# A change to a kernel

A Trainium2 kernel in raw Bass. Each change is traced through the code before it is run; then its result is given, and at the end why.

## The inputs

From the reference program:

~~~python
D_MODEL = 2048
BATCH = 1
SEQ = 256
DEPTH = 2
N_MIXERS = 2
N_RET_LAYERS = (DEPTH + 1) // 2
N_GDN_LAYERS = DEPTH // 2
N_MEM = 256
MIX_WIDTH = 2 * D_MODEL
TOK_WIDTH = 3 * MIX_WIDTH // 4
MEM_WIDTH = MIX_WIDTH - TOK_WIDTH
QK_HEAD_DIM = 128
N_QK_HEADS = TOK_WIDTH // 256
QK_WIDTH = N_QK_HEADS * QK_HEAD_DIM
RET_V_HEAD_DIM = TOK_WIDTH // N_QK_HEADS
GDN_V_HEAD_DIM = 128
N_GDN_V_HEADS = TOK_WIDTH // GDN_V_HEAD_DIM
GDN_GQA = N_GDN_V_HEADS // N_QK_HEADS
MEM_HEADS = 4
MEM_HEAD_DIM = MEM_WIDTH // MEM_HEADS
CONV_WIDTH = 4
CHUNK = 64
ROPE_BASE = 10000.0
CONV_CH = 2 * QK_WIDTH + TOK_WIDTH
RET_COLS = CONV_CH + MEM_WIDTH + MIX_WIDTH
GDN_COLS = RET_COLS + 2 * N_GDN_V_HEADS
DEEPNORM_ALPHA = (2.0 * DEPTH) ** 0.25
DEEPNORM_BETA = (8.0 * DEPTH) ** -0.25
LN_EPS = 1e-5
NORM_EPS = 1e-6
DEPTH_2 = 1
MIX_WIDTH_2 = D_MODEL
POOL_WIDTH = MIX_WIDTH_2 // 2
POOL_WINDOWS = (2, 4, 8, 16)
POOL_GROUP = POOL_WIDTH // len(POOL_WINDOWS)
HGRN_HEAD_DIM = 128
def setup_inputs(seed=0):
    out = dict(first_inputs(seed))
    for name, value in second_inputs(seed + 1).items():
        if name != "x":
            out[name + "_2"] = value
    return out
def setup_inputs(seed=0):
    import zlib
    import numpy as np
    out = dict(_drawn_inputs(seed))
    spreads = {}
    factors = {'ret_norm_g': 8.0,
     'gdn_norm_g': 21.652,
     'pool_b_2': 5.017,
     'mem': 3.738,
     'w_mem_kv': 3.703}
    for name, (base, spread) in spreads.items():
        noise = np.random.default_rng([zlib.crc32(name.encode()), seed]).standard_normal(out[name].shape)
        drawn = base * np.exp(spread * noise) if base else spread * noise
        out[name] = jnp.asarray(drawn.astype(out[name].dtype))
    for name, factor in factors.items():
        out[name] = (out[name] * factor).astype(out[name].dtype)
    return out
~~~

## The kernel

This version passes the check below. Parts that the changes do not touch are left out, as marked.

~~~python
import math
from contextlib import ExitStack
import numpy as np
import concourse.bass as bass
from concourse import mybir
P = 128
SEQ, D = 256, 2048
TT = SEQ // P
MIX = 2 * D
TOK = 3 * MIX // 4
MEMW = MIX - TOK
QKW = TOK // 2
CONV = 2 * QKW + TOK
NVH = TOK // P
# ... lines 15 to 17 left out
GROUPS = TOK // COL
MGROUPS = MEMW // COL
BR = GROUPS + MGROUPS
# ... lines 21 to 24 left out
FF = 4 * D
FFG = FF // COL
W2IN = 1024 + 4 * 1024
LEVELS = [2 ** i for i in range(7)]
# ... lines 29 to 35 left out
C_FREQ = C_LV + 7 * P
C_MAIN = C_FREQ + 64
# ... lines 38 to 53 left out
        at = C_DEC + h * 2 * P
# ... lines 55 to 58 left out
        at = C_POOL + n * 3 * P
# ... lines 60 to 91 left out
def fill(phase, step, g=0):
    for bank in range(4):
        before = 0
        for name, rounds, steps in PHASES:
# ... lines 96 to 105 left out
U_GDN = U_KV1 + 4
# ... lines 107 to 109 left out
U_MLP = U_P0 + 6
UNITS = U_MLP + 2 * FFG
# ... lines 112 to 114 left out
W_GDN = W_KV1 + 4
W_ATT1 = W_GDN + 3 * GROUPS
W_HG = W_ATT1 + 4
W_MLP = W_HG + 10
B_L1, B_HG, B_MLP = BR, 2 * BR, 2 * BR + 4
def build(nc, x_in, mem_in, pos_in, w_ret, ret_g, w_gdn, conv_w, a_log, dt_bias, gdn_g, w_kv, w_out,
# ... lines 121 to 125 left out
    with ExitStack() as ctx:
# ... lines 127 to 137 left out
        x_sb = sb("x_sb", TT * D)
        kv = sb("kv", 2 * 8 * SEQ)
        mk, mv, y_sb = kv[:, 0:8 * SEQ], kv[:, 8 * SEQ:], kv[:, :]
        cst = sb("cst", C_MAIN)
# ... lines 142 to 144 left out
        gates = sb("gates", 6 * TT * NVH)
        eps_sb, lb, pos_sb = sb("eps_sb", 2), sb("lb", 16), sb("pos_sb", TT, i32)
        n0, n1 = sb("n0", 1024), sb("n1", 1024)
        zs, br = sb("zs", 1024), sb("br", 1024)
# ... lines 149 to 164 left out
        wide_taken = sem("wide_taken")
# ... lines 166 to 169 left out
        mem_loaded = [sem(f"mem_loaded{c}") for c in range(4)]
# ... lines 171 to 179 left out
        def _(sp):
            def load(m, j, first, second):
                if not (isinstance(m, int) and m == 0):
                    sp.wait_ge(lo_ready, 8 * m + 2 * j - 6)
                view = raw[j][:, :].rearrange("p (k c) -> p k c", k=KB)
                for dst, src in ((first[0](view), first[1]), (second[0](view), second[1])):
                    sp.dma_start(dst, src.rearrange("(k p) c -> p k c", p=P)).then_inc(raw_loaded[j], 16)
            def wide(m, w, col):
                for j in range(4):
                    load(m, j,
                         (lambda v: v[:, 0:2, :], w[COL * j:COL * j + 256, ds(col, COL)]),
                         (lambda v: v[:, 2:4, :], w[COL * j + 256:COL * j + COL, ds(col, COL)]))
# ... lines 192 to 196 left out
                         (lambda v: v[:, :, 256:512], w[rows, ds(QKW + 256 * g, 256)]))
            def tall(m, w, row):
                for j in range(4):
                    for_cols = slice(COL * j, COL * (j + 1))
# ... lines 201 to 206 stand in the diff
            def layer(m, w, wo):
                wide_qk(m, w, 0)
                wide(m + 1, w, 2 * QKW)
                wide(m + 2, w, CONV + MEMW)
                with sp.Fori(1, GROUPS) as g:
                    at = 4 * g + (m - 1)
                    wide_qk(at, w, g)
                    wide(at + 1, w, 2 * QKW + COL * g)
                    wide(at + 2, w, CONV + MEMW + COL * g)
                    tall(at + 3, wo, COL * (g - 1))
                m += 3 + 4 * (GROUPS - 1)
                for g in range(MGROUPS):
                    wide(m, w, CONV + COL * g)
                    wide(m + 1, w, CONV + MEMW + TOK + COL * g)
                    tall(m + 2, wo, COL * (GROUPS + g - 1))
                    m += 3
                tall(m, wo, COL * (BR - 1))
# ... lines 224 to 241 left out
            for c in range(4):
                for t in range(TT):
                    sp.wait_ge(s["out_ready"], 2 * c + t + 1)
                    at = t * D + c * COL
                    sp.dma_start(out[0, t * P:(t + 1) * P, c * COL:(c + 1) * COL], x_sb[:, at:at + COL]).then_inc(s["stored"], 16)
            sp.wait_ge(s["stored"], 16 * 8)
# ... lines 248 to 259 left out
        def _(pe):
# ... lines 261 to 278 left out
            def wide(m, pair, taken, added, between=None):
                if not (isinstance(taken, int) and taken == 0):
                    pe.wait_ge(wide_taken, 2 * taken)
                if not (isinstance(added, int) and added <= 0):
                    pe.wait_ge(out_added, 2 * added)
                for j in range(4):
                    sub(m, j, a_hi, a_lo, 4 * j, pair, j == 0, j == 3, between)
# ... lines 286 to 288 left out
            def tall(m, b, pair, taken, parts, between=None, added=None, after_tall=False):
                operand, first = (b_hi, b_lo), 0
                if parts[0] == "pool":
                    pe.wait_ge(s["pool_in"], parts[1] + 1)
                    operand, first = (a_hi, a_lo), KB * parts[1]
                else:
                    in_place(parts[0], "ba", parts[1])
                    in_place(parts[0], "bb", parts[1])
                pe.wait_ge(wide_taken, 2 * taken - 2)
                if added is not None:
                    pe.wait_ge(out_added, 2 * added)
                for j in range(4):
                    if j == 1:
                        pe.wait_ge(wide_taken, 2 * taken)
                    if after_tall or j >= 2:
                        pe.wait_ge(out_added, 2 * (4 * b + j - 1))
                    sub(m, j, *operand, first, (pair + j) % 2, True, True, between)
# ... lines 306 to 325 left out
            def turn_mem(phase, layer):
                for c in range(4):
                    pe.wait_ge(mem_loaded[c], 16 * (layer + 1))
# ... lines 329 to 332 left out
            def branch(phase, g, b):
                pe.wait_ge(s["branch_ready"], b + 1)
                turn_natural(phase, ("ba", "bb"), g, br)
            def kv_units(phase, m, w, turned, added, first=None):
                a_in_place(turned)
                def keys(c):
                    def between(j):
                        if j == 1:
                            pe.wait_ge(wide_taken, 2 * (w + c + 1))
                            turn_natural(phase, (f"k{c}a", f"k{c}b"), 0, n0)
# ... lines 343 to 358 left out
            def ret_out(g):
                pe.wait_ge(wide_taken, 2 * (W_RET + 3 * g + 2))
# ... lines 361 to 368 left out
            def gdn_gates():
                pe.wait_ge(s["ab_lo"], 1)
                dst, done = take("gates", "ab")
                n = 2 * NVH
                for t in range(TT):
                    for k in range(16):
                        at = k * SEQ + t * P
                        h, l = a_hi[:, at:at + P], a_lo[:, at:at + P]
                        w_h, w_l = (w[:, k * n:(k + 1) * n] for w in (b_hi, b_lo))
                        pe.matmul(dst[:, t * n:(t + 1) * n], l, w_h, start=k == 0, stop=False)
# ... lines 379 to 384 stand in the diff
                    pe.matmul(dst[:, 0:n], lhs, gates[:, 0:n], start=True, stop=True).then_inc(done, 1)
            def head(t, buf, hh):
                return buf[:, t * COL + hh * P:t * COL + (hh + 1) * P]
            def gdn_qk(g):
                pe.wait_ge(wide_taken, 2 * (W_GDN + 3 * g + 1))
                turn_natural("gdn", ("q", "k"), g, n0)
# ... lines 391 to 433 left out
            def gdn_level_n(g, n):
                size, last = LEVELS[n], n == len(LEVELS) - 1
                for t in range(TT):
                    in_place("gdn", f"p{size}_{t}", g)
                    dst, done = take("gdn", f"n{size}_{t}", g)
                    def half(ap, side):
                        return ap.rearrange("p (n two s) -> p n two s", two=2, s=size)[:, :, side, :]
# ... lines 441 to 447 left out
            def gdn_v(g):
                pe.wait_ge(wide_taken, 2 * (W_GDN + 3 * g + 2))
# ... lines 450 to 485 left out
            def att_q(phase, g, w):
                pe.wait_ge(wide_taken, 2 * (w + 1))
# ... lines 488 to 516 left out
            def layer(m, w, b0, steps, phase, att):
                def body(g, pair, first=False):
                    at = m if first else 4 * g + (m - 1)
                    wq = w + 3 * g
                    b = b0 + g - 1
                    def in_v(q):
                        if not first:
                            steps(g - 1, 40 + q)
                        steps(g, 8 + q)
                    def in_z(q):
                        steps(g - 1, 48 + q)
                        steps(g, 16 + q)
                    def in_first_z(q):
# ... lines 530 to 536 stand in the diff
                        wide(at, pair, wq - 1, 4 * b - 1, lambda q: steps(g - 1, 32 + q))
                        wide(at + 1, 1 - pair, wq, 4 * b, in_v)
                        wide(at + 2, pair, wq + 1, 0, in_z)
                        tall(at + 3, b, 1 - pair, wq + 3, (phase, g - 1), lambda q: steps(g, 24 + q))
# ... lines 541 to 547 left out
                for g in range(MGROUPS):
# ... lines 549 to 554 left out
                    def in_z(q):
                        if g == 0:
                            steps(GROUPS - 1, 40 + q)
                        if g == 0 and q == 7:
                            steps(GROUPS - 1, 48)
                        if q == 3:
                            att_q(att, g, w + 2 * g)
                        if q == 7:
                            att_scores(att, g)
                    def in_out(q):
                        if q == 3:
# ... lines 566 to 576 stand in the diff
                    ret_qk(g)
                if q == 15:
                    ret_scores(g)
                if q == 19:
                    ret_out(g)
                if q == 37:
                    branch("ret", g, g)
            def gdn_steps(g, q):
# ... lines 585 to 604 left out
            def hgrn_turn(g, n):
                pe.wait_ge(wide_taken, 2 * (W_HG + 4 * g + 1 + n))
# ... lines 607 to 631 left out
            def hgrn_out(g):
                pe.wait_ge(wide_taken, 2 * (W_HG + 4 * g + 3))
# ... lines 634 to 644 left out
            def pool_bands(g):
                src = (n0, n1)[g]
                pe.wait_ge(wide_taken, 2 * (W_HG + 8 + g + 1))
# ... lines 648 to 681 left out
            pe.wait_ge(s["consts_loaded"], 16)
            pe.wait_ge(s["x_loaded"], 16)
# ... lines 684 to 705 left out
            def beside(n):
                def between(q):
                    for g in range(2):
                        hgrn_steps(g, 8 * (n - 2 - 4 * g) + q)
# ... lines 710 to 721 left out
            for n in range(8):
                wide(U_HG + n, n % 2, w + max(n - 1, 0), 4 * B_HG, beside(n))
            wide(U_P0, 0, w + 7, 4 * B_HG, beside(8))
            tall(U_P0 + 1, B_HG, 1, w + 9, ("hgrn", 0), beside(9))
            wide(U_P0 + 2, 1, w + 9, 4 * B_HG + 3, in_p1)
            tall(U_P0 + 3, B_HG + 1, 0, w + 10, ("hgrn", 1), in_o1, added=4 * B_HG + 4)
            tall(U_P0 + 4, B_HG + 2, 0, w + 10, ("pool", 0), after_tall=True)
# ... lines 729 to 745 stand in the diff
            def half(m, q):
                j = q // 2
                if q % 2 == 0:
                    act.wait_ge(raw_loaded[j], 32 * m + 32)
                if not (isinstance(m, int) and 8 * m + q < 4):
                    act.wait_ge(sub_used, 8 * m + q - 3)
                act.activation(whi[q % 4][:, :], raw[j][:, (q % 2) * HALF:(q % 2 + 1) * HALF], ACT.Copy).then_inc(hi_ready, 1)
            def hi(m, j):
                half(m, 2 * j)
                half(m, 2 * j + 1)
            def unit(m, between=None, first=0):
                for q in range(2 * first, 8):
                    half(m, q)
                    if between:
# ... lines 760 to 765 stand in the diff
            def wide_out(m, pair, func, dst, norm=None):
                act.wait_ge(sub_used, 8 * m + 8)
                for t in range(TT):
                    scale = 1.0 if norm is None else inverse_rms(norm)[:, t:t + 1]
                    act.activation(dst(t), acc[pair][t][:, :], func, scale=scale).then_inc(wide_taken, 1)
            def gate(n):
                return gates[:, n * TT * NVH:(n + 1) * TT * NVH].rearrange("p (t c) -> p t c", t=TT)
            def tiles(buf):
                return lambda t: buf[:, t * COL:(t + 1) * COL]
            def full(phase, step, g=0):
                b, n = fill(phase, step, g)
                act.wait_ge(filled[b], n)
                return bank[b], emptied[b]
# ... lines 779 to 794 left out
            def b_parts(phase, g, used, scale=None):
                if used is not None:
                    act.wait_ge(sub_used, 8 * used)
                for n, step in enumerate(("ba", "bb")):
                    b, _ = full(phase, step, g)
                    if scale is None:
                        op = act.activation(b_hi[:, n * COL:(n + 1) * COL], b[:, :], ACT.Copy)
                    else:
                        for k in range(2):
                            at = n * COL + k * SEQ
                            op = act.activation(b_hi[:, at:at + SEQ], b[:, k * SEQ:(k + 1) * SEQ], ACT.Copy,
                                                scale=scale(2 * n + k))
                    op.then_inc(b_hi_in, 1)
            def mem_load(layer, c):
                src = mem_in[0][:, c * COL:(c + 1) * COL].rearrange("(t p) c -> p t c", p=P)
                dst = (n1, n0, cv, sq)[c][:, :].rearrange("p (t c) -> p t c", t=TT)
                act.dma_start(dst, src).then_inc(mem_loaded[c], 16)
            def mem_parts(phase, used):
                if used:
                    act.wait_ge(sub_used, 8 * used)
                for f in range(8):
                    b, _ = full(phase, f"f{f}")
                    act.activation(a_hi[:, f * COL:(f + 1) * COL], b[:, :], ACT.Copy).then_inc(a_hi_in, 1)
            def kv_slots(phase, m, middle=lambda: None):
                def k_out(c, n):
                    def between(j):
                        if j == 0:
                            wide_out(m + n, n % 2, ACT.Copy, tiles(n0))
                        if j == 2:
                            for i, step in enumerate("ab"):
                                at = (4 * c + 2 * i) * SEQ
                                copy_out(phase, f"k{c}{step}", 0, mk[:, at:at + COL])
# ... lines 827 to 830 left out
                unit(m + 1, k_out(0, 0))
                middle()
                unit(m + 2, k_out(1, 1))
                unit(m + 3, v_out(0, 2))
                return v_out(1, 3)
            def root(n, dst, src, count, scale):
                act.wait_ge(s["stats"], n)
# ... lines 838 to 844 stand in the diff
                    def in_qk(q):
                        if isinstance(g, int) and g == 1 and q == 2:
                            z_out(phase, 0, m + 2, 0)
                        steps(g - 1, 32 + q, before, 1 - pair)
                    def in_v(q):
                        if not first:
                            steps(g - 1, 40 + q, before, 1 - pair)
                        steps(g, 8 + q, at, pair)
                    def in_z(q):
                        steps(g - 1, 48 + q, before, 1 - pair)
                        steps(g, 16 + q, at, pair)
                    def in_out(q):
                        if q == 2:
# ... lines 858 to 864 stand in the diff
                            steps(g, 16 + 2 * q, at, pair)
                            steps(g, 17 + 2 * q, at, pair)
                    else:
                        unit(at, in_qk)
                        unit(at + 1, in_v)
                        unit(at + 2, in_z)
# ... lines 871 to 877 left out
                for g in range(MGROUPS):
# ... lines 879 to 894 left out
                    def in_out(q):
                        if g == 0 and q in (0, 2):
                            steps(GROUPS - 1, 48 + 2 * q, m - 4, 1)
                        if q == 2:
                            act.wait_ge(s["branch_ready"], b)
                            wide_out(m + 1, 1, ACT.Silu, tiles(zs))
                            for t in range(TT):
                                bk, done = full(att, f"s{t}", g)
                                act.wait_ge(s["mneg"], 2 * (n_att(att) + g) + t + 1)
# ... lines 904 to 909 left out
                        if q == 6:
                            for n, step in enumerate(("pa", "pb")):
                                copy_out(att, step, g, ui[:, n * COL:(n + 1) * COL])
                    unit(m, in_q)
# ... lines 914 to 922 stand in the diff
                def column(k):
                    return small[:, 104 + k:105 + k]
                act.activation(small[:, 104:108], cols[:, ds(4 * g + C_RG, 4)], ACT.Copy).then_inc(s["scale_ready"], 1)
                act.wait_ge(s["scale_ready"], g + 1)
# ... lines 927 to 957 left out
            def gdn_steps(g, n, at, pair):
# ... lines 959 to 984 left out
                if n == 22:
# ... lines 986 to 988 left out
                    for i, buf in enumerate((dn, dt_)):
                        act.activation(buf[:, :], buf[:, :], ACT.Exp, scale=1.0 if i else -1.0).then_inc(s["decay_ready"], 1)
# ... lines 991 to 1028 left out
                act.activation(small[:, 242 + 2 * n:244 + 2 * n], small[:, 148:150], ACT.Sqrt, scale=1.0 / D, bias=eps_sb[:, 1:2])\
                    .then_inc(s["rms_root"], 1)
            def x_square_sums(n):
                act.wait_ge(s["x_final"], 16 + 8 * (n // 2))
                for t in range(TT):
# ... lines 1034 to 1040 stand in the diff
                        op = act.activation(zs[:, t * COL:(t + 1) * COL], y_sb[:, t * D + c * COL:t * D + (c + 1) * COL], ACT.Square,
# ... lines 1042 to 1047 stand in the diff
            def broadcast(dst, row):
                act.dma_start(dst, row.partition_broadcast(P)).then_inc(s["rows_spread"], 16)
            act.dma_start(cst[:, 0:P], consts[:, 0:P]).then_inc(s["ident_loaded"], 16)
            for c in range(4):
# ... lines 1052 to 1056 left out
                act.dma_start(zs[at:at + rows.shape[0], 0:P], rows).then_inc(s["rows_loaded"], 16)
                at += rows.shape[0]
            for i in range(2):
                for j in range(2):
# ... lines 1061 to 1071 stand in the diff
                    for r, rows in enumerate((N_ROWS, 96, 96)):
                        op = act.activation(cols[:, r * P:r * P + rows], acc[1][0][:, r * P:r * P + rows], ACT.Copy)
                    op.then_inc(s["cols_ready"], 1)
            def rotation_and_bound():
                act.wait_ge(s["trig_arg"], 1)
                act.activation(gates[:, 0:4 * 64], gates[:, 0:4 * 64], ACT.Sin).then_inc(s["trig_ready"], 1)
# ... lines 1078 to 1091 left out
            act.wait_ge(s["branch_ready"], B_L1)
# ... lines 1093 to 1098 left out
            n48 = 2 * NVH
            act.dma_start(n0[:, 0:16 * n48].rearrange("p (k c) -> p k c", k=16),
                          w_gdn[0][:, CONV + MEMW + MIX:].rearrange("(k p) c -> p k c", p=P)).then_inc(s["ab_loaded"], 16)
            act.dma_start(n1[:, 0:NVH], dt_bias[0].partition_broadcast(P)).then_inc(s["ab_loaded"], 16)
            act.dma_start(n1[:, NVH:n48], a_log[0].partition_broadcast(P)).then_inc(s["ab_loaded"], 16)
# ... lines 1104 to 1106 left out
            act.activation(b_hi[:, 0:16 * n48], n0[:, 0:16 * n48], ACT.Copy).then_inc(s["ab_hi"], 1)
            a_parts("x1", U_KV1 + 4)
            b, _ = full("gates", "ab")
            ab = b[:, 0:2 * n48].rearrange("p (t c) -> p t c", t=TT)
            act.activation(gate(2), ab[:, :, NVH:], ACT.Sigmoid).then_inc(s["gate_step"], 1)
            act.wait_ge(s["gate_dve"], 1)
            act.activation(n1[:, 160:208], n1[:, 112:160], ACT.Exp, scale=-1.0).then_inc(s["gate_step"], 1)
# ... lines 1114 to 1125 stand in the diff
            layer_norm(1)
            a_parts("h2", U_ATT1 + 5, C_MP)
            x_square_sums(0)
            act.wait_ge(s["inverse_rms"], 1)
            def hgrn_steps(g, q):
# ... lines 1131 to 1148 left out
                for n in range(8):
                    if q == (9 if n < 2 else 8 + 2 * n):
                        act.wait_ge(s["lev_arg"], 8 * g + n + 1)
                        buf = (sq, br)[n % 2]
                        act.activation(buf[:, :], buf[:, :], ACT.Exp).then_inc(s["lev_exp"], 1)
# ... lines 1154 to 1157 left out
            def beside(n):
                def between(q):
                    for g in range(2):
                        hgrn_steps(g, 8 * (n - 2 - 4 * g) + q)
                return between
            def pool_parts(g):
                act.wait_ge(s["pool_mapped"], g + 1)
                act.activation(a_hi[:, g * KB * SEQ:(g + 1) * KB * SEQ], (sq, br)[g][:, :], ACT.Copy).then_inc(s["pool_hi"], 1)
# ... lines 1166 to 1168 left out
            def in_o0(q):
# ... lines 1170 to 1172 left out
                if q == 6:
                    b, c = fill("hgrn", "o1", 1)
                    act.wait_ge(filled[b], c)
                    act.dma_start(big[:, 2048:2048 + 4 * 384], consts[:, C_POOL:C_POOL + 4 * 384]).then_inc(s["pool_loaded"], 16)
# ... lines 1177 to 1192 left out
            unit(U_HG, beside(0), 2)
            for n in range(1, 9):
                unit(U_HG + n, beside(n))
            unit(U_P0 + 1, in_o0)
            unit(U_P0 + 2, in_p1)
# ... lines 1198 to 1205 stand in the diff
            x_square_sums(2)
            act.wait_ge(s["inverse_rms"], 2)
            def relu_out(g, pair):
                act.wait_ge(s["branch_ready"], g + (B_MLP - 2))
                wide_out(2 * g + (U_MLP - 1) if not isinstance(g, int) or g else U_MLP, pair, ACT.Relu, tiles(n0), 2)
            def mlp(g, pair):
                def in_wide(q):
                    if q == 5:
                        b_parts("mlp", g - 1, 2 * g + (U_MLP - 1))
                unit(2 * g + (U_MLP - 1), in_wide)
                unit(2 * g + U_MLP, lambda q: relu_out(g, pair) if q == 2 else None)
# ... lines 1217 to 1219 left out
            for j in range(1, 4):
                hi(U_MLP + 1, j)
                if j == 2:
                    b_parts("mlp", 0, None)
            unit(U_MLP + 2, lambda q: relu_out(1, 1) if q == 2 else None)
            mlp(2, 0)
            with act.Fori(1, (FFG - 2) // 2) as r:
# ... lines 1227 to 1235 stand in the diff
            tt, ts, stt = dve.tensor_tensor, dve.tensor_scalar, dve.scalar_tensor_tensor
            MUL, ADD, SUB, MAX, MIN = ALU.mult, ALU.add, ALU.subtract, ALU.max, ALU.min
            one_row = ones[:, 0:1].to_broadcast([P, SEQ])
            def full(phase, step, g=0):
                b, n = fill(phase, step, g)
                dve.wait_ge(filled[b], n)
                return bank[b], emptied[b]
# ... lines 1243 to 1273 left out
            def b_parts(phase, g, i, scale=None):
                for n, step in enumerate(("ba", "bb")):
                    b, done = full(phase, step, g)
                    dve.wait_ge(b_hi_in, 2 * i + n + 1)
                    hi = b_hi[:, n * COL:(n + 1) * COL].bitcast(f32)
                    lo = b_lo[:, n * COL:(n + 1) * COL]
                    if scale is None:
                        op = tt(lo, b[:, :], hi, SUB)
                    else:
                        for k in range(2):
                            c = slice(k * SEQ, (k + 1) * SEQ)
                            op = stt(out=lo[:, c], in0=b[:, c], scalar=scale(2 * n + k), in1=hi[:, c], op0=MUL, op1=SUB)
                    op.then_inc(done, 1)
            def add(m, j, pair, dst):
                dve.wait_ge(sub_used, 8 * m + 2 * j + 2)
                for t in range(TT):
                    to = dst[:, t * D + j * COL:t * D + (j + 1) * COL]
                    tt(to, acc[(pair + j) % 2][t][:, :], to, ADD).then_inc(out_added, 1)
# ... lines 1292 to 1295 left out
            def gated(i, phase, g, w, src):
                dve.wait_ge(wide_taken, 2 * (w + 1))
                tt(br[:, :], src, zs[:, :], MUL).then_inc(s["branch_ready"], 1)
            def ret_rotate(g, first):
                dve.wait_ge(wide_taken, 2 * (W_RET + 3 * g + 1))
# ... lines 1301 to 1311 left out
                for half, op in enumerate((SUB, ADD)):
                    a, b, to = (x[:, :].rearrange("p (h two c) -> p h two c", two=2, c=64)[:, :, half, :] for x in (sq, dn, cv))
                    last = tt(to, a, b, op)
                last.then_inc(s["rot_ready"], 1)
            def ret_decay(g, first):
                dve.wait_ge(s["decay_loaded"], 16 * g + 16)
                for h in range(2):
# ... lines 1319 to 1323 left out
                    tt(pi[:, to + SEQ:to + 384], b[:, SEQ:384], dec[:, 0:P], MUL).then_inc(done, 1)
            def ret_norm(g):
# ... lines 1326 to 1330 left out
                for n in range(4):
                    last = dve.bn_aggr(small[:, 24 + 2 * n:26 + 2 * n], small[:, 6 * n:6 * n + 6])
                last.then_inc(s["stats"], 1)
# ... lines 1334 to 1336 left out
                for h in range(2):
                    b, done = full("ret", f"o{h}", g)
                    for t in range(TT):
                        n = 2 * h + t
                        last = ts(ui[:, t * COL + h * SEQ:t * COL + (h + 1) * SEQ], b[:, t * SEQ:(t + 1) * SEQ],
                                  small[:, 24 + 2 * n:25 + 2 * n], small[:, 40 + n:41 + n], SUB, MUL)
                    last.then_inc(done, 1)
# ... lines 1344 to 1357 left out
            def conv_tap(dst, first_tile, tap):
                src = by(cb[:, :], 4)
                for c in range(4):
                    at = 64 + 8 * tap + first_tile + c
                    w, x, y = small[:, at:at + 1], src[:, c, tap:tap + SEQ], dst[:, c * SEQ:(c + 1) * SEQ]
                    if tap == 0:
                        last = ts(y, x, w, None, MUL)
                    else:
                        last = stt(out=y, in0=x, scalar=w, in1=y, op0=MUL, op1=ADD)
                if tap < 3:
                    dve.drain()
                else:
                    last.then_inc(s["conv_done"], 1)
# ... lines 1371 to 1382 left out
            def gdn_unit(g):
                dve.tensor_copy(by(small[:, 0:48], 12), by(gates[:, :], 12)[:, :, ds(4 * g, 4)]).then_inc(s["gs_ready"], 1)
# ... lines 1385 to 1389 left out
                tt(cv[:, COL:], cv[:, COL:], lw[:, COL:], MUL).then_inc(s["unit_ready"], 1)
            def gdn_mid(g, adds):
# ... lines 1392 to 1394 left out
                for buf, op in ((dn, MAX), (dt_, MIN)):
                    for t in range(TT):
                        for hh in range(4):
                            last = ts(per(t, buf, hh), rows[t][0][:, hh * P:(hh + 1) * P], small[:, 8 + 4 * t + hh:9 + 4 * t + hh],
                                      0.0, SUB, op)
                        if buf is dt_:
                            last.then_inc(rows[t][1], 1)
# ... lines 1402 to 1407 left out
                for t in range(TT):
                    for hh in range(4):
                        at = (2 * t + hh // 2) * P
                        last = stt(out=per(t, lw, hh), in0=kk[:, at:at + P], scalar=small[:, 16 + 4 * t + hh:17 + 4 * t + hh],
                                   in1=per(t, dn, hh), op0=MUL, op1=MUL)
                last.then_inc(kk_done, 1)
# ... lines 1414 to 1416 left out
                for t in range(TT):
                    c = slice(t * COL, (t + 1) * COL)
                    tt(by(xi[:, c], 4), by(xi[:, c], 4), spread(ident, 4), ADD).then_inc(s["lower_ready"], 1)
                qk, qk_done = full("gdn", "qk", g)
                for t in range(TT):
                    for v in range(2):
                        to = by(dt_[:, t * COL:(t + 1) * COL], 4).rearrange("p (h v) c -> p h v c", v=2)[:, :, v, :]
                        last = tt(to, to, by(qk[:, 2 * t * P:2 * (t + 1) * P], 2), MUL)
                last.then_inc(qk_done, 1)
# ... lines 1426 to 1438 left out
                for hh in range(4):
                    last = ts(per(0, xi, hh), kn[:, (hh // 2) * P:(hh // 2 + 1) * P], small[:, 32 + hh:33 + hh], None, MUL)
                last.then_inc(s["kn_ready"], 1)
# ... lines 1442 to 1444 left out
                for hh in range(4):
                    last = stt(out=per(1, xi, hh), in0=b[:, hh * P:(hh + 1) * P], scalar=small[:, 44 + hh:45 + hh],
                               in1=per(1, n1, hh), op0=MUL, op1=ADD)
                last.then_inc(done, 1)
# ... lines 1449 to 1455 left out
            def gdn_out(g):
                copied("gdn", "qs", g)
                b, done = full("gdn", "o1", g)
                tt(dn[:, COL:], b[:, :], kn[:, :], ADD).then_inc(done, 1)
# ... lines 1460 to 1463 left out
                dve.wait_ge(wide_taken, 2 * (W_GDN + 3 * g + 3))
                for t in range(TT):
                    for hh in range(4):
                        n = 4 * t + hh
                        last = stt(out=per(t, br, hh), in0=per(t, dn, hh), scalar=small[:, 234 + n:235 + n], in1=per(t, zs, hh),
                                   op0=MUL, op1=MUL)
                last.then_inc(s["branch_ready"], 1)
# ... lines 1471 to 1486 left out
            def gdn_level_n(g, n):
# ... lines 1488 to 1491 left out
                for t in range(TT):
# ... lines 1493 to 1497 left out
                    last = tt(halves(ui, 1), halves(ui, 1), res(0), SUB)
                    if not last_level:
                        last = tt(halves(xi, 0), halves(xi, 0), res(256), SUB)
# ... lines 1501 to 1503 left out
            def att_mid(att, n, g, w, i, adds):
# ... lines 1505 to 1517 left out
                for t in range(TT):
                    b, done = full(att, f"o{t}", g)
                    for h in range(2):
                        c = 2 * t + h
                        last = ts(pi[:, c * SEQ:(c + 1) * SEQ], b[:, h * SEQ:(h + 1) * SEQ], small[:, 124 + c:125 + c], None, MUL)
# ... lines 1523 to 1541 left out
            def layer(m, w, b0, body, end, att, n_att):
                body(0, m, 0, True)
                body(1, m + 3, 1)
                with dve.Fori(0, (GROUPS - 2) // 2) as r:
                    for g, pair in ((2 * r + 2, 0), (2 * r + 3, 1)):
                        body(g, 4 * g + (m - 1), pair)
                m += 3 + 4 * (GROUPS - 1)
                w += 3 * GROUPS
                for g in range(MGROUPS):
                    i = b0 + GROUPS + g
                    if g == 0:
                        end(GROUPS - 1, i - 1)
                    else:
                        b_parts(att, g - 1, i - 1)
                    att_mid(att, n_att + g, g, w, i, lambda j: add(m + 2, j, 0, x_sb))
                    m += 3
                b_parts(att, MGROUPS - 1, b0 + BR - 1)
                for j in range(4):
                    add(m, j, 0, x_sb)
                    dve.drain()
                    for t in range(TT):
                        at = 170 + 6 * (4 * t + j)
                        dve.bn_stats(small[:, at:at + 6], x_sb[:, t * D + j * COL:t * D + (j + 1) * COL])
                dve.drain()
            def layer_norm(i, part=None):
                for t in range(TT):
                    last = dve.bn_aggr(small[:, 156 + 2 * t:158 + 2 * t], small[:, 170 + 24 * t:194 + 24 * t])
                last.then_inc(s["ln_stats"], 1)
# ... lines 1570 to 1587 left out
            dve.wait_ge(s["consts_loaded"], 16)
# ... lines 1589 to 1610 left out
            ts(gates[:, 0:2 * P], gates[:, 0:2 * P], PI_BELOW, -PI_BELOW, MIN, MAX).then_inc(s["trig_arg"], 1)
            dve.wait_ge(s["cols_ready"], 1)
            tt(lb[:, 0:8], cols[:, C_LB:C_LB + 8], cols[:, C_LB + 8:C_LB + 16], SUB).then_inc(s["lb_arg"], 1)
# ... lines 1614 to 1622 left out
            n48 = 2 * NVH
            dve.wait_ge(s["ab_hi"], 1)
            tt(b_lo[:, 0:16 * n48], n0[:, 0:16 * n48], b_hi[:, 0:16 * n48].bitcast(f32), SUB).then_inc(s["ab_lo"], 1)
# ... lines 1626 to 1631 left out
            dve.wait_ge(s["gate_step"], 1)
            tt(by(xa, TT), b[:, 0:2 * n48].rearrange("p (t c) -> p t c", t=TT)[:, :, 0:NVH], spread(n1[:, 0:NVH], TT), ADD)
            dve.drain()
            stt(out=xs, in0=xa, scalar=-1.0, in1=xa, op0=MUL, op1=MAX).then_inc(s["gate_dve"], 1)
            ts(xa, xa, 0.0, None, MAX)
            dve.drain()
            dve.wait_ge(s["gate_step"], 4)
            tt(xa, xa, n1[:, 208:256], ADD).then_inc(done, 1)
# ... lines 1640 to 1644 left out
            tt(n1[:, 288:336], b[:, 0:n48], gates[:, n48:2 * n48], SUB).then_inc(done, 1)
            stt(out=gates[:, 5 * n48:6 * n48], in0=gates[:, 2 * n48:3 * n48], scalar=-1.0, in1=gates[:, 3 * n48:4 * n48], op0=MUL, op1=MUL)\
                .then_inc(s["gate_dve"], 1)
            dve.wait_ge(s["gate_dve"], 2)
            dve.wait_ge(s["gate_step"], 5)
# ... lines 1650 to 1654 left out
            def add_normalised(n, w, done, part=None):
# ... lines 1656 to 1659 left out
                def chunk(c):
# ... lines 1661 to 1665 left out
                    for t in range(TT):
                        tt(xs[t], xs[t], ys[t], ADD).then_inc(done, 1)
# ... lines 1668 to 1698 left out
            def hgrn_arg(g, n):
# ... lines 1700 to 1704 left out
                tt(compact(buf[:, COL:], size), mid, left, SUB).then_inc(s["lev_arg"], 1)
            def hgrn_scale(g, n):
# ... lines 1707 to 1714 left out
                tt(sides(ks, size)[0], sides(lw, size)[0], compact(buf[:, COL:], size), MUL).then_inc(s["lev_ready"], 1)
            def hgrn_diagonal(g):
                for t in range(TT):
                    b, done = full("hgrn", f"d{t}", g)
                    to = dt_.rearrange("p (h t c) -> p h t c", t=TT, c=P)[:, :, t, :]
                    tt(to, by(b[:, :], 4), spread(ident, 4), MUL).then_inc(done, 1)
                dve.drain()
            def hgrn_place(g, n):
# ... lines 1723 to 1728 left out
                for i in range(8):
# ... lines 1730 to 1732 left out
                    last = dve.copy_predicated(to, mask, compact(b[:, i * 64:(i + 1) * 64], size))
                last.then_inc(done, 1)
                dve.drain()
            def hgrn_end(g, between=lambda n: None):
                dve.wait_ge(wide_taken, 2 * (W_HG + 4 * g + 4))
                for t in range(TT):
                    b, done = full("hgrn", f"o{t}", g)
                    tt(cb[:, t * COL:(t + 1) * COL], b[:, :], zs[:, t * COL:(t + 1) * COL], MUL).then_inc(done, 1)
                between(0)
                head_norm(cb, sq, 2 * GROUPS + g, lambda: between(1))
                dve.tensor_copy(br[:, :], sq[:, :]).then_inc(s["branch_ready"], 1)
# ... lines 1744 to 1765 left out
            def pool_scaled(g):
                dst = (sq, br)[g]
                for n, step in enumerate(("ya", "yb")):
                    b, done = full("pool", step, g)
                    for c in range(2):
                        i = 4 * g + 2 * n + c
                        last = ts(dst[:, (2 * n + c) * SEQ:(2 * n + c + 1) * SEQ], b[:, c * SEQ:(c + 1) * SEQ],
                                  cols[:, C_PB + i:C_PB + i + 1], cols[:, C_PS + i:C_PS + i + 1], ADD, MUL)
                    last.then_inc(done, 1)
                dve.drain()
                dve.tensor_copy(small[:, 0:1], dst[:, 0:1]).then_inc(s["pool_mapped"], 1)
            def pool_parts(g):
                at = slice(g * KB * SEQ, (g + 1) * KB * SEQ)
                dve.wait_ge(s["pool_hi"], g + 1)
                tt(a_lo[:, at], (sq, br)[g][:, :], a_hi[:, at].bitcast(f32), SUB).then_inc(s["pool_in"], 1)
# ... lines 1781 to 1787 left out
            add(U_P0 + 3, 3, 0, y_sb)
            for m in (U_P0 + 4, U_P0 + 5):
                for j in range(4):
                    add(m, j, 0, y_sb)
            dve.wait_ge(s["rows_spread"], 16 * 5)
            add_normalised(1, big[:, 0:D], s["x_final"], lambda f: a_part(f, "h3", 5, C_LP))
# ... lines 1794 to 1814 stand in the diff
INPUTS = ["x", "mem", "positions", "w_in_ret", "ret_norm_g", "w_in_gdn", "conv_w", "a_log", "dt_bias", "gdn_norm_g",
          "w_mem_kv", "w_out", "ln_g", "ln_b", "w_in_2", "pool_w_2", "pool_b_2", "pool_scale_2", "lb_logits_2",
          "hgrn_norm_w_2", "w_out_2", "norm_mix_pre_2", "norm_mix_post_2", "norm_mlp_pre_2", "norm_mlp_post_2",
          "w_mlp_in_2", "w_mlp_out_2"]
# ... lines 1819 to 1829 left out
~~~

## The check

Each version is built for the chip and then run in the instruction-level simulator with its race detector on. The run must end, and the outputs must be finite and agree with the reference within bounds. A version can fail by a data race, a semaphore race, a deadlock, NaN or inf, wrong values, a read of memory that it has not written, or a refusal by the build. The simulator fills memory that was never written with NaN and refuses most reads of bytes that still belong to an earlier tile.

## Change 1, to the kernel above

~~~diff
--- before.py
+++ after.py
@@ -201,6 +201,7 @@
                     load(m, j,
                          (lambda v: v[:, 0:2, :], w[ds(row, 256), for_cols]),
                          (lambda v: v[:, 2:4, :], w[ds(row + 256, 256), for_cols]))
+            sp.wait_ge(mem_loaded[1], 16)
             def kv_units(m, layer):
                 for c in range(4):
                     wide(m + c, w_kv[layer], COL * c)
@@ -379,6 +380,8 @@
                         pe.matmul(dst[:, t * n:(t + 1) * n], h, w_l, start=False, stop=False)
                         mm = pe.matmul(dst[:, t * n:(t + 1) * n], h, w_h, start=False, stop=k == 15)
                 mm.then_inc(done, 1)
+            def gdn_sums():
+                n = 2 * NVH
                 pe.wait_ge(s["g_ready"], 1)
                 for step, lhs in (("cum", tri), ("last", ones[:, :])):
                     dst, done = take("gates", step)
@@ -530,7 +533,7 @@
                         steps(g, 16 + 2 * q)
                         steps(g, 17 + 2 * q)
                     if first:
-                        wide(at, pair, wq, 0)
+                        wide(at, pair, wq, 0, lambda q: gdn_sums() if phase == "gdn" and q == 3 else None)
                         wide(at + 1, 1 - pair, wq, 4 * b0, in_v)
                         wide(at + 2, pair, wq + 1, 4 * b0, in_first_z)
                     else:
@@ -566,11 +569,12 @@
                             att_turn(att, g)
                         if q == 5:
                             att_out(att, g)
+                        if q == 7 and g == MGROUPS - 1:
+                            branch(att, g, b)
                     wide(m, 0, w + 2 * g, 4 * (b - 1), in_q)
                     wide(m + 1, 1, w + 2 * g, 4 * (b - 1), in_z)
                     tall(m + 2, b - 1, 0, w + 2 * g + 2, (att, g - 1) if g else (phase, GROUPS - 1), in_out)
                     m += 3
-                branch(att, MGROUPS - 1, b0 + BR - 1)
                 tall(m, b0 + BR - 1, 0, w + 4, (att, MGROUPS - 1), after_tall=True)
             def ret_steps(g, q):
                 if q == 11:
@@ -729,17 +733,16 @@
             tall(U_P0 + 5, B_HG + 3, 0, w + 10, ("pool", 1), after_tall=True)
             turn_x("h3", x_sb, 3)
             a_in_place("h3")
-            def mlp(g, pair):
+            def mlp(g, pair, last=None):
                 b = g + (B_MLP - 1)
                 wide(2 * g + (U_MLP - 1), pair, g + (W_MLP - 1), 4 * b - 1,
                      lambda q: branch("mlp", g - 1, b - 2) if q == 3 else None)
-                tall(2 * g + U_MLP, b, 1 - pair, g + (W_MLP + 1), ("mlp", g - 1), added=4 * b)
+                tall(2 * g + U_MLP, b, 1 - pair, g + (W_MLP + 1), ("mlp", g - 1), last, added=4 * b)
             wide(U_MLP, 0, W_MLP, 4 * B_MLP)
             with pe.Fori(0, (FFG - 2) // 2) as r:
                 mlp(2 * r + 1, 1)
                 mlp(2 * r + 2, 0)
-            mlp(FFG - 1, 1)
-            branch("mlp", FFG - 1, B_MLP + FFG - 3)
+            mlp(FFG - 1, 1, lambda q: branch("mlp", FFG - 1, B_MLP + FFG - 3) if q == 6 else None)
             tall(UNITS - 1, B_MLP + FFG - 1, 0, W_MLP + FFG, ("mlp", FFG - 1), after_tall=True)
         @block.scalar
         def _(act):
@@ -760,6 +763,11 @@
                         between(q)
             def loads(step):
                 return lambda q: step(q // 2) if q % 2 else None
+            def last_unit(m, parts):
+                for q in range(8):
+                    if q == 3:
+                        parts()
+                    half(m, q)
             def ahead(m):
                 hi(m, 0)
                 hi(m, 1)
@@ -838,7 +846,7 @@
                 act.activation(small[:, dst:dst + count], src, ACT.Sqrt, scale=scale, bias=eps_sb[:, 1:2]).then_inc(s["root_ready"], 1)
             def head_roots(n):
                 root(n, 226, small[:, 218:226], 8, 1.0 / P)
-            def layer(m, w, b0, steps, phase, att):
+            def layer(m, w, b0, steps, phase, att, first_steps=None):
                 def body(g, pair, first=False):
                     at = m if first else 4 * g + (m - 1)
                     before = m if isinstance(g, int) and g == 1 else at - 4
@@ -858,7 +866,7 @@
                             z_out(phase, g, at + 2, pair)
                         steps(g, 24 + q, at, pair)
                     if first:
-                        unit(at, None, 2)
+                        unit(at, first_steps, 2)
                         unit(at + 1, in_v)
                         for q in range(8):
                             half(at + 2, q)
@@ -914,9 +922,7 @@
                     unit(m + 1, in_z)
                     unit(m + 2, in_out)
                     m += 3
-                ahead(m)
-                b_parts(att, MGROUPS - 1, m)
-                unit(m, None, 2)
+                last_unit(m, lambda: b_parts(att, MGROUPS - 1, m))
             def n_att(att):
                 return 0 if att == "att0" else MGROUPS
             def ret_scale(g):
@@ -1034,7 +1040,7 @@
                     act.activation(big[:, 4096:6144], x_sb[:, t * D:(t + 1) * D], ACT.Square, accum_out=small[:, 148 + t:149 + t])
                     act.drain()
                 rms_root(n)
-            def y_square_sums(n, b):
+            def y_square_sums(n, b, between=lambda c: None):
                 for c in range(4):
                     act.wait_ge(out_added, 2 * (4 * b + c + 1))
                     for t in range(TT):
@@ -1042,6 +1048,8 @@
                                             accum_out=small[:, 140 + 4 * t + c:141 + 4 * t + c])
                     if c < 3:
                         act.drain()
+                        for k in {1: (0, 1), 2: (2, 3)}.get(c, ()):
+                            between(k)
                 op.then_inc(s["y_squared"], 1)
                 act.wait_ge(s["y_summed"], n // 2 + 1)
                 rms_root(n)
@@ -1061,11 +1069,11 @@
                     src = conv_w[0][2 * i + j].rearrange("(r p) -> r p", p=P)
                     act.dma_start(zs[48 * j:48 * j + 48, (i + 1) * P:(i + 2) * P], src).then_inc(s["rows_loaded"], 16)
             act.dma_start(pos_sb[:, :], pos_in[0].rearrange("(t p) -> p t", p=P), allow_slow_non_contiguous=True).then_inc(s["pos_loaded"], 16)
-            act.dma_start(x_sb[:, :].rearrange("p (t c) -> p t c", t=TT), x_in[0].rearrange("(t p) c -> p t c", p=P)).then_inc(s["x_loaded"], 16)
-            act.dma_start(cst[:, P:], consts[:, P:C_MAIN]).then_inc(s["consts_loaded"], 16)
             ahead(U_KV0)
             act.wait_ge(s["ones_made"], 3)
             mem_parts("mem0", 0)
+            act.dma_start(x_sb[:, :].rearrange("p (t c) -> p t c", t=TT), x_in[0].rearrange("(t p) c -> p t c", p=P)).then_inc(s["x_loaded"], 16)
+            act.dma_start(cst[:, P:], consts[:, P:C_MAIN]).then_inc(s["consts_loaded"], 16)
             def columns_out(q):
                 if q == 7:
                     act.wait_ge(s["cols_turned"], 1)
@@ -1114,12 +1122,15 @@
             act.wait_ge(s["gate_step"], 2)
             act.activation(n1[:, 208:256], n1[:, 160:208], ACT.Ln, bias=1.0).then_inc(s["gate_step"], 1)
             act.activation(n1[:, 256:256 + NVH], n1[:, NVH:n48], ACT.Exp).then_inc(s["gate_step"], 1)
-            b, done = full("gates", "cum")
-            act.activation(gates[:, n48:2 * n48], b[:, 0:n48], ACT.Copy)
-            act.activation(gates[:, 3 * n48:4 * n48], b[:, 0:n48], ACT.Exp).then_inc(done, 1)
-            act.wait_ge(s["gate_dve"], 2)
-            act.activation(gates[:, 4 * n48:5 * n48], n1[:, 288:336], ACT.Exp).then_inc(s["gate_step"], 1)
-            layer(U_GDN, W_GDN, B_L1, gdn_steps, "gdn", "att1")
+            def gate_sums(q):
+                if q != 7:
+                    return
+                b, done = full("gates", "cum")
+                act.activation(gates[:, n48:2 * n48], b[:, 0:n48], ACT.Copy)
+                act.activation(gates[:, 3 * n48:4 * n48], b[:, 0:n48], ACT.Exp).then_inc(done, 1)
+                act.wait_ge(s["gate_dve"], 2)
+                act.activation(gates[:, 4 * n48:5 * n48], n1[:, 288:336], ACT.Exp).then_inc(s["gate_step"], 1)
+            layer(U_GDN, W_GDN, B_L1, gdn_steps, "gdn", "att1", gate_sums)
             act.wait_ge(s["branch_ready"], 2 * BR)
             ln_rows(1)
             ahead(U_HG)
@@ -1198,8 +1209,7 @@
             unit(U_P0 + 3, in_o1)
             unit(U_P0 + 4, lambda q: pool_parts(1) if q == 1 else None)
             unit(U_P0 + 5)
-            ahead(U_MLP)
-            y_square_sums(1, B_HG + 3)
+            y_square_sums(1, B_HG + 3, lambda c: half(U_MLP, c))
             act.wait_ge(s["x_final"], 18)
             broadcast(big[:, 2048:2048 + D], mlp_post[0])
             a_parts("h3", U_P0 + 6, C_LP)
@@ -1227,9 +1237,7 @@
                 mlp(2 * r + 1, 1)
                 mlp(2 * r + 2, 0)
             mlp(FFG - 1, 1)
-            ahead(UNITS - 1)
-            b_parts("mlp", FFG - 1, UNITS - 1)
-            unit(UNITS - 1, None, 2)
+            last_unit(UNITS - 1, lambda: b_parts("mlp", FFG - 1, UNITS - 1))
             y_square_sums(3, B_MLP + FFG - 1)
         @block.vector
         def _(dve):
@@ -1794,21 +1802,22 @@
             invert_rms(2).then_inc(s["inverse_rms"], 1)
             dve.memset(y_sb, 0.0)
             dve.drain()
+            def mlp_squares(g):
+                dve.wait_ge(wide_taken, 2 * g + 2 * W_MLP + 2)
+                tt(br[:, :], n0[:, :], n0[:, :], MUL).then_inc(s["branch_ready"], 1)
             def mlp(g, pair):
-                dve.wait_ge(wide_taken, 2 * g + 2 * W_MLP)
-                tt(br[:, :], n0[:, :], n0[:, :], MUL).then_inc(s["branch_ready"], 1)
+                if not (isinstance(g, int) and g == FFG):
+                    mlp_squares(g - 1)
                 b_parts("mlp", g - 1, g + (B_MLP - 3))
                 for j in range(4):
-                    add(2 * g + U_MLP, j, 1 - pair, y_sb)
+                    if isinstance(g, int) and g == FFG - 1 and j == 2:
+                        mlp_squares(g)
+                    add(2 * g + U_MLP if not isinstance(g, int) or g < FFG else UNITS - 1, j, 1 - pair, y_sb)
             with dve.Fori(0, (FFG - 2) // 2) as r:
                 mlp(2 * r + 1, 1)
                 mlp(2 * r + 2, 0)
             mlp(FFG - 1, 1)
-            dve.wait_ge(wide_taken, 2 * (W_MLP + FFG))
-            tt(br[:, :], n0[:, :], n0[:, :], MUL).then_inc(s["branch_ready"], 1)
-            b_parts("mlp", FFG - 1, FFG + B_MLP - 3)
-            for j in range(4):
-                add(UNITS - 1, j, 0, y_sb)
+            mlp(FFG, 1)
             dve.wait_ge(s["rows_spread"], 16 * 6)
             add_normalised(3, big[:, 2048:2048 + D], s["out_ready"])
     return nc
~~~

### Trace

1. The hunks, in order.
- SP: new `sp.wait_ge(mem_loaded[1], 16)` before the first weight load.
- PE: the "cum"/"last" gate matmuls become `gdn_sums`, called at q == 3 of the first gdn `wide`.
- PE: the last attention `branch` moves into `in_out` at q == 7; the last mlp `branch` moves to q == 6 of the tall of `mlp(FFG - 1)`.
- ACT: `last_unit` runs `b_parts` before half 3; used at both layer ends and at `UNITS - 1`.
- ACT: `first_steps` hook; `gate_sums` at q == 7 of unit `U_GDN` (gates, n1[:, 288:336], gate_dve, gate_step).
- ACT: `y_square_sums` issues four halves of `U_MLP` between chunks, replacing `ahead(U_MLP)`.
- ACT: the `x_sb` and `cst[:, P:]` DMAs move after `mem_parts("mem0", 0)`.
- DVE: `mlp_squares`; the last square moves before add j == 2 of `mlp(FFG - 1)`.

2. SP wait. Is mem_loaded[1] raised without SP? `mem_load` is an ACT DMA, apparently in the `for c in range(4)` after the ident load, ahead of `ahead(U_KV0)`; the loop body is left out. The second increment (to 32) belongs to layer 1, which needs SP's weights, so 16 is met only by the first load. No cycle.

3. Later x and consts loads. ACT now passes `ones_made >= 3` and eight `full("mem0", f)` waits before issuing them. PE fills those in `turn_mem`. PE's `pe.wait_ge(s["consts_loaded"], 16)` and `x_loaded` stand at lines 682 to 683; DVE's consts wait is at 1588. A cycle exists if `turn_mem("mem0")` comes after 682, or `ones_made` or DVE's mem0 low parts come after 1588. Lines 648 to 681, 684 to 705 and 1570 to 1587 are left out. Printed evidence: `cst[:, 0:P]` has its own DMA and semaphore `ident_loaded`, so the turns have an identity without `consts_loaded`. The printed lines show no cycle.

4. `last_unit` at a layer end, unit m. Half q waits `sub_used >= 8m + q - 3`; `whi` has 4 slots. Halves 0, 1, 2 need 8m-3, 8m-2, 8m-1, all from unit m-1. `b_parts(att, 1, m)` waits `sub_used >= 8m` and the filled banks "ba", "bb". Half 3 needs 8m. Half 4 needs 8m+1, which needs PE's `in_place` of ba/bb, given by the parts issued before it. The old order was halves 0 to 3, parts, halves 4 to 7; the only swap is parts against half 3, and both wait 8m. The b_hi overwrite is still behind `sub_used >= 8 * used`.

5. PE `branch(att, 1, b)` at q == 7 of tall m+2. With `tall(m + 2, b - 1, ...)`, b for g = 1 is b0 + 7 = b0 + BR - 1 (GROUPS = 6, MGROUPS = 2, COL = 512), the same count as before. It waits `branch_ready >= b + 1`. DVE raises it in `att_mid(..., lambda j: add(m + 2, j, 0, x_sb))`. If add j = 3 (`sub_used >= 8(m+2) + 8`) precedes the gating, it needs half 7's increment. `between(7)` following half 7's matmuls satisfies this, as ACT's `unit` orders it (`half`, then `between`); `sub` (261 to 278) and att_mid's body are left out. With nothing issued between half 7 and the old call site, the PE stream is unchanged in that reading.

6. `gdn_sums` on PE at q == 3 of unit U_GDN. It waits `g_ready`, which DVE raises after `gate_step >= 4`; ACT raises steps 1 to 4 before `layer`. PE halves 0 to 3 were converted by an `ahead` (ACT starts `unit(at, first_steps, 2)` at half 4); their low parts by DVE or another engine in left-out lines. "cum" and "last" are two takes; `fill` assigns banks by a static table of phases, and no other take is issued in that first `wide`, whose hook was empty. The per-bank order ab, cum, last, gdn steps is kept. If "last" shared cum's bank, PE would wait for ACT's `done` at q == 7, while ACT's half 5 waits `sub_used >= 8m + 2`, half 7 waits 8m + 4: PE has completed halves 0 to 3, giving 8m + 4. So ACT reaches `gate_sums` even then.

7. `gate_sums` on ACT after half 7. `full("gates","cum")` is met by step 6. `gate_dve >= 2` needs DVE line 1645 to 1647, after it reads `gates[:, n48:2*n48]`, ordered by left-out lines 1640 to 1644 as before, with unchanged counts. PE halves 4 to 7 need low parts: `lo_ready` is raised by an unprinted engine. If DVE makes them inside `body(0)`, they come after `gate_step >= 5`, which ACT raises without needing PE past q = 3. No cycle either way. DVE's `gdn_unit` read of gates stays behind `gate_step >= 5`. n0 is written at `wide_out` of unit m, later on ACT, and its ab weights were consumed before "ab" filled.

8. `y_square_sums(1, ..., between)`. c = 1 issues halves 0, 1; c = 2 issues halves 2, 3 of U_MLP; hi_ready order is unchanged. With U_MLP = U_P0 + 6, half 3 waits `sub_used >= 8 U_MLP`, the end of tall U_P0 + 5, which needs `out_added` from DVE adds only. Chunk 3 needs that same point. Halves write `whi`, squares write `zs` and small[140:148]: disjoint. `op` remains the c = 3 square, since `between` does not rebind it.

9. DVE mlp, FFG = 16. Trip g = 1: `mlp_squares(0)` waits 2·W_MLP + 2, equal to the old 2·1 + 2·W_MLP. g = 15: `mlp_squares(14)` waits 2·W_MLP + 30, as before; at j = 2 `mlp_squares(15)` waits 2·W_MLP + 32, the old final value. `mlp(16, 1)`: no square, `b_parts("mlp", 15, 16 + B_MLP - 3)`, add unit UNITS - 1 with pair 1 - 1 = 0: identical. In the Fori, g is not an int, so unit 2g + U_MLP.

10. Early write of `br` in `mlp_squares(15)`. Who last read br? PE's `branch("mlp", 14)` turns. DVE has passed `full("mlp","ba",14)` and "bb" in `b_parts`, so those reads are complete. n0 is written by `relu_out(15)` at ACT q == 2 of unit T = U_MLP + 30, needing `sub_used >= 8T` and an earlier branch_ready; its `wide_taken` increments order the read. No later write of n0 occurs in the mlp.

11. Cycle test in tall T (pair 0, b = B_MLP + 14). PE waits: j = 1 `wide_taken >= 2(W_MLP + 16)`; j = 2 `out_added >= 2(4b + 1)` (add 0); j = 3 `2(4b + 2)` (add 1). DVE does add 0 (8T + 2), add 1 (8T + 4), the square, then add 2. At q = 6 PE waits `branch_ready >= B_MLP + 14`, raised by that square, which depends on nothing after q = 3. The count matches the old call. ACT's `last_unit` halves 0 to 2 need 8T + 5 to 8T + 7; the turn banks were emptied by DVE's `b_parts` for 14. ACT's parts wait 8(T+1), so b_hi is not overwritten while T reads it.

12. Weighing. No new tile, operand form or space. The riskiest new access is the early write of `br`, closed by `full(phase, step, g)` in DVE's `b_parts("mlp", 14)`. The remaining doubt is a start-up cycle (step 3) or att_mid ordering (step 5) in left-out lines, a deadlock if present. The printed lines point to a pass.

Verdict before the run: it passes the check (chance of passing: 73 in 100).

### Result

The version passed the check.

## Why change 1 passed

A near version deadlocked:

~~~text
DeadlockException: Deadlock detected!
simulate(): machine quiescent with 9 timeline(s) still parked — deadlock:
  Core 0: PE waits for DVE, DVE waits for PE.
  The program has branches, so an instruction said to be still to come may never run.
  Core 0: PE is stuck at I-12361 (EventSemaphore, just before kernel.py:317): branch_ready (Sem126) is 33 and must be >= 34. DVE I-18216 (TensorTensor, kernel.py:1816) would add 1, but comes 2 instructions after I-18213, where DVE is stuck.
[cut]
~~~

From that version to this one (the hunks that bear on the fault; one other is left out):

~~~diff
--- before.py
+++ after.py
@@ -1803,19 +1803,20 @@
             dve.memset(y_sb, 0.0)
             dve.drain()
+            def mlp_squares(g):
+                dve.wait_ge(wide_taken, 2 * g + 2 * W_MLP + 2)
+                tt(br[:, :], n0[:, :], n0[:, :], MUL).then_inc(s["branch_ready"], 1)
             def mlp(g, pair):
-                dve.wait_ge(wide_taken, 2 * g + 2 * W_MLP)
-                tt(br[:, :], n0[:, :], n0[:, :], MUL).then_inc(s["branch_ready"], 1)
+                if not (isinstance(g, int) and g == FFG):
+                    mlp_squares(g - 1)
                 b_parts("mlp", g - 1, g + (B_MLP - 3))
                 for j in range(4):
-                    add(2 * g + U_MLP, j, 1 - pair, y_sb)
+                    if isinstance(g, int) and g == FFG - 1 and j == 2:
+                        mlp_squares(g)
+                    add(2 * g + U_MLP if not isinstance(g, int) or g < FFG else UNITS - 1, j, 1 - pair, y_sb)
             with dve.Fori(0, (FFG - 2) // 2) as r:
                 mlp(2 * r + 1, 1)
                 mlp(2 * r + 2, 0)
             mlp(FFG - 1, 1)
-            dve.wait_ge(wide_taken, 2 * (W_MLP + FFG))
-            tt(br[:, :], n0[:, :], n0[:, :], MUL).then_inc(s["branch_ready"], 1)
-            b_parts("mlp", FFG - 1, FFG + B_MLP - 3)
-            for j in range(4):
-                add(UNITS - 1, j, 0, y_sb)
+            mlp(FFG, 1)
             dve.wait_ge(s["rows_spread"], 16 * 6)
             add_normalised(3, big[:, 2048:2048 + D], s["out_ready"])
~~~

The weakest place is the last mlp branch. PE now calls `branch("mlp", FFG - 1, B_MLP + FFG - 3) if q == 6` inside tall T = U_MLP + 30. With BR = 8, B_MLP = 20 and FFG = 16, it waits `branch_ready >= b + 1` = 34, the message's "is 33 and must be >= 34".

In the near version the square that raises this count followed all four adds of `mlp(FFG - 1, 1)`. Each add waits `dve.wait_ge(sub_used, 8 * m + 2 * j + 2)`, so j = 3 needs 8T + 8, the end of the tall. PE, parked at q == 6, can give at most 8T + 7. That add is likely I-18213, where DVE is stuck; the message does not name it. The original kernel has the same DVE order and was safe because PE called `branch` only after the tall.

The line that keeps this version right is `if isinstance(g, int) and g == FFG - 1 and j == 2: mlp_squares(g)`. The square now follows only adds 0 and 1 (8T + 4) and `wide_taken >= 2 * W_MLP + 32`.

The rule comes from the code and the message: an increment must not queue behind a wait that needs work its waiter has yet to issue. On the chip: not run.

The trace in hindsight. Step 11 decided it: PE's wait of B_MLP + 14 = 34 is met by a square needing only 8T + 4. Step 12 ranked the `br` overwrite as riskiest, though the near version broke at step 11's cycle.

Step 8 says tall U_P0 + 5 "needs `out_added` from DVE adds only"; it also waits `pool_in >= 2` and `wide_taken >= 2 * (w + 10)`, both counts reached before chunk 0 is squared (PE already passed the same `wide_taken` count in tall U_P0 + 3), so its conclusion stands.

Steps 2, 3, 5, 6 and 7 rested on left-out lines (the `mem_load` loop, start-up order, `sub`, `att_mid`, `g_ready`, `lo_ready`). The run settles the start-up and `att_mid` doubts for the simulator: no cycle.

To carry over. When a semaphore wait moves from after a matmul unit into its middle, find the increment in the producing engine's program order and check that every wait ahead of it needs only progress made before the new wait point, with the last trip counted in real numbers.
